# Output projection rescheduled: three two-block products in the second half, with matching weight packing and final-normalisation order

A Trainium2 kernel in Tile, reviewed for correctness before it was run.

## The reference

~~~python
import math
import jax, jax.numpy as jnp
from jax import lax
import numpy as np
D_MODEL = 4096
BATCH = 1
SEQ = 256
DEPTH = 1
MIX_WIDTH = 2 * D_MODEL
D_SSM = MIX_WIDTH // 2
SSM_HEADDIM = 64
SSM_HEADS = D_SSM // SSM_HEADDIM
SSM_GROUPS = 8
SSM_HEADS_PER_GROUP = SSM_HEADS // SSM_GROUPS
SSM_STATE = 128
SSM_CHUNK = 128
D_XBC = D_SSM + 2 * SSM_GROUPS * SSM_STATE
D_LRU = MIX_WIDTH - D_SSM
LRU_BLOCK = 256
LRU_HEADS = D_LRU // LRU_BLOCK
LRU_C = 8.0
CONV_WIDTH = 4
NORM_EPS = 1e-5
DEEPNORM_ALPHA = (2.0 * DEPTH) ** 0.25
DEEPNORM_BETA = (8.0 * DEPTH) ** -0.25
SPLIT_SIZES = (D_SSM, D_XBC, SSM_HEADS, D_LRU, D_LRU)
SPLIT_POINTS = tuple(int(v) for v in np.cumsum(SPLIT_SIZES)[:-1])
D_IN_PROJ = sum(SPLIT_SIZES)
kernel_name = "hymba_style_ssd_rglru_deepnorm"
def _causal_depthwise_conv(u, w, b):
    ch = u.shape[-1]
    y = lax.conv_general_dilated(
        u, w[:, None, :].astype(u.dtype), window_strides=(1,),
        padding=[(w.shape[0] - 1, 0)],
        dimension_numbers=("NWC", "WIO", "NWC"), feature_group_count=ch)
    return y + b.astype(u.dtype)
def _segsum(a):
    t = a.shape[-1]
    a_rep = jnp.broadcast_to(a[..., None], a.shape + (t,))
    strict = jnp.tril(jnp.ones((t, t), dtype=bool), -1)
    seg = jnp.cumsum(jnp.where(strict, a_rep, 0.0), axis=-2)
    lower = jnp.tril(jnp.ones((t, t), dtype=bool))
    return jnp.where(lower, seg, -jnp.inf)
def _ssd_chunked(xh, dt, a, bm, cm):
    bsz, s = xh.shape[0], xh.shape[1]
    nc = s // SSM_CHUNK
    g, r, p, n = SSM_GROUPS, SSM_HEADS_PER_GROUP, SSM_HEADDIM, SSM_STATE
    x = (xh * dt[..., None]).reshape(bsz, nc, SSM_CHUNK, g, r, p)
    a_dt = (dt * a).reshape(bsz, nc, SSM_CHUNK, g, r).transpose(0, 3, 4, 1, 2)
    bm = bm.reshape(bsz, nc, SSM_CHUNK, g, n)
    cm = cm.reshape(bsz, nc, SSM_CHUNK, g, n)
    a_cs = jnp.cumsum(a_dt, axis=-1)
    lmat = jnp.exp(_segsum(a_dt))
    cb = jnp.einsum("bclgn,bcsgn->bgcls", cm, bm)
    y_diag = jnp.einsum("bgcls,bgrcls,bcsgrp->bclgrp", cb, lmat, x)
    decay_states = jnp.exp(a_cs[..., -1:] - a_cs)
    states = jnp.einsum("bclgn,bgrcl,bclgrp->bcgrpn", bm, decay_states, x)
    chunk_tot = jnp.pad(a_cs[..., -1], [(0, 0), (0, 0), (0, 0), (1, 0)])
    decay_chunk = jnp.exp(_segsum(chunk_tot))
    states = jnp.concatenate([jnp.zeros_like(states[:, :1]), states], axis=1)
    prev_states = jnp.einsum("bgrzc,bcgrpn->bzgrpn", decay_chunk, states)[:, :-1]
    y_off = jnp.einsum("bclgn,bcgrpn,bgrcl->bclgrp", cm, prev_states, jnp.exp(a_cs))
    return (y_diag + y_off).reshape(bsz, s, g, r, p)
def _lin_combine(c1, c2):
    a1, b1 = c1
    a2, b2 = c2
    return (a1 * a2, a2 * b1 + b2)
def _hybrid_layer(x, w_in, ssd_conv_w, ssd_conv_b, ssd_dt_bias, ssd_a_log, ssd_d,
                  ssd_norm_w, lru_conv_w, lru_conv_b, lru_wa, lru_ba, lru_wx, lru_bx,
                  lru_lambda, w_out, ln_g, ln_b):
    dtype = x.dtype
    bsz, s, _ = x.shape
    f32 = jnp.float32
    proj = x @ w_in.astype(dtype)
    z, xbc, dt_raw, lx, lg = jnp.split(proj, SPLIT_POINTS, axis=-1)
    xbc = jax.nn.silu(_causal_depthwise_conv(xbc, ssd_conv_w, ssd_conv_b))
    xs, bm, cm = jnp.split(xbc, (D_SSM, D_SSM + SSM_GROUPS * SSM_STATE), axis=-1)
    g, r = SSM_GROUPS, SSM_HEADS_PER_GROUP
    xs_h = xs.astype(f32).reshape(bsz, s, g, r, SSM_HEADDIM)
    bm = bm.astype(f32).reshape(bsz, s, g, SSM_STATE)
    cm = cm.astype(f32).reshape(bsz, s, g, SSM_STATE)
    dt = jax.nn.softplus(dt_raw.astype(f32) + ssd_dt_bias.astype(f32)).reshape(bsz, s, g, r)
    a = -jnp.exp(ssd_a_log.astype(f32)).reshape(g, r)
    y = _ssd_chunked(xs_h, dt, a, bm, cm) + ssd_d.astype(f32).reshape(g, r)[..., None] * xs_h
    y = y.reshape(bsz, s, D_SSM) * jax.nn.silu(z.astype(f32))
    yg = y.reshape(bsz, s, SSM_GROUPS, D_SSM // SSM_GROUPS)
    yg = yg * lax.rsqrt(jnp.mean(yg * yg, axis=-1, keepdims=True) + NORM_EPS)
    ssd_out = (yg.reshape(bsz, s, D_SSM) * ssd_norm_w.astype(f32)).astype(dtype)
    u = _causal_depthwise_conv(lx, lru_conv_w, lru_conv_b)
    ub = u.reshape(bsz, s, LRU_HEADS, LRU_BLOCK)
    gate_r = jax.nn.sigmoid(jnp.einsum("bshi,hij->bshj", ub, lru_wa.astype(dtype)) + lru_ba.astype(dtype))
    gate_i = jax.nn.sigmoid(jnp.einsum("bshi,hij->bshj", ub, lru_wx.astype(dtype)) + lru_bx.astype(dtype))
    gate_r = gate_r.reshape(bsz, s, D_LRU).astype(f32)
    gate_i = gate_i.reshape(bsz, s, D_LRU).astype(f32)
    log_a = -LRU_C * jax.nn.softplus(-lru_lambda.astype(f32)) * gate_r
    a_t = jnp.exp(log_a)
    b_t = jnp.sqrt(-jnp.expm1(2.0 * log_a)) * (gate_i * u.astype(f32))
    _, h = lax.associative_scan(_lin_combine, (a_t, b_t), axis=1)
    lru_out = (h * jax.nn.silu(lg.astype(f32))).astype(dtype)
    mix = jnp.concatenate([ssd_out, lru_out], axis=-1)
    res = (DEEPNORM_ALPHA * x + mix @ w_out.astype(dtype)).astype(f32)
    mu = jnp.mean(res, axis=-1, keepdims=True)
    var = jnp.mean(jnp.square(res - mu), axis=-1, keepdims=True)
    out = (res - mu) * lax.rsqrt(var + NORM_EPS) * ln_g.astype(f32) + ln_b.astype(f32)
    return out.astype(dtype)
def setup_inputs(seed: int = 0) -> dict:
    key = jax.random.key(seed)
    ks = jax.random.split(key, 20)
    f32 = jnp.float32
    L = DEPTH
    x = jax.random.normal(ks[0], (BATCH, SEQ, D_MODEL), f32)
    w_in = jax.random.normal(ks[1], (L, D_MODEL, D_IN_PROJ), f32) * D_MODEL ** -0.5
    ssd_conv_w = jax.random.normal(ks[2], (L, CONV_WIDTH, D_XBC), f32) * CONV_WIDTH ** -0.5
    ssd_conv_b = jax.random.normal(ks[3], (L, D_XBC), f32) * 0.01
    dt0 = jnp.exp(jax.random.uniform(ks[4], (L, SSM_HEADS), f32)
                  * (math.log(0.1) - math.log(0.001)) + math.log(0.001))
    ssd_dt_bias = dt0 + jnp.log(-jnp.expm1(-dt0))
    ssd_a_log = jnp.log(jax.random.uniform(ks[5], (L, SSM_HEADS), f32, 1.0, 16.0))
    ssd_d = 1.0 + 0.01 * jax.random.normal(ks[6], (L, SSM_HEADS), f32)
    ssd_norm_w = 1.0 + 0.01 * jax.random.normal(ks[7], (L, D_SSM), f32)
    lru_conv_w = jax.random.normal(ks[8], (L, CONV_WIDTH, D_LRU), f32) * CONV_WIDTH ** -0.5
    lru_conv_b = jax.random.normal(ks[9], (L, D_LRU), f32) * 0.01
    lru_wa = jax.random.normal(ks[10], (L, LRU_HEADS, LRU_BLOCK, LRU_BLOCK), f32) * LRU_BLOCK ** -0.5
    lru_ba = jax.random.normal(ks[11], (L, LRU_HEADS, LRU_BLOCK), f32) * 0.01
    lru_wx = jax.random.normal(ks[12], (L, LRU_HEADS, LRU_BLOCK, LRU_BLOCK), f32) * LRU_BLOCK ** -0.5
    lru_bx = jax.random.normal(ks[13], (L, LRU_HEADS, LRU_BLOCK), f32) * 0.01
    a_c = jax.random.uniform(ks[14], (L, D_LRU), f32, 0.9, 0.999)
    a_base = a_c ** (1.0 / LRU_C)
    lru_lambda = jnp.log(a_base) - jnp.log1p(-a_base)
    w_out = jax.random.normal(ks[15], (L, MIX_WIDTH, D_MODEL), f32) * (MIX_WIDTH ** -0.5) * DEEPNORM_BETA
    ln_g = 1.0 + 0.01 * jax.random.normal(ks[16], (L, D_MODEL), f32)
    ln_b = 0.01 * jax.random.normal(ks[17], (L, D_MODEL), f32)
    return {"x": x, "w_in": w_in, "ssd_conv_w": ssd_conv_w, "ssd_conv_b": ssd_conv_b,
            "ssd_dt_bias": ssd_dt_bias, "ssd_a_log": ssd_a_log, "ssd_d": ssd_d,
            "ssd_norm_w": ssd_norm_w, "lru_conv_w": lru_conv_w, "lru_conv_b": lru_conv_b,
            "lru_wa": lru_wa, "lru_ba": lru_ba, "lru_wx": lru_wx, "lru_bx": lru_bx,
            "lru_lambda": lru_lambda, "w_out": w_out, "ln_g": ln_g, "ln_b": ln_b}
def reference(x, w_in, ssd_conv_w, ssd_conv_b, ssd_dt_bias, ssd_a_log, ssd_d, ssd_norm_w,
              lru_conv_w, lru_conv_b, lru_wa, lru_ba, lru_wx, lru_bx, lru_lambda,
              w_out, ln_g, ln_b):
    h = x
    for layer in range(DEPTH):
        h = _hybrid_layer(h, w_in[layer], ssd_conv_w[layer], ssd_conv_b[layer],
                          ssd_dt_bias[layer], ssd_a_log[layer], ssd_d[layer],
                          ssd_norm_w[layer], lru_conv_w[layer], lru_conv_b[layer],
                          lru_wa[layer], lru_ba[layer], lru_wx[layer], lru_bx[layer],
                          lru_lambda[layer], w_out[layer], ln_g[layer], ln_b[layer])
    return h
_first_inputs = setup_inputs
def setup_inputs(seed=0):
    import zlib
    import numpy as np
    out = dict(_first_inputs(seed))
    spreads = {}
    factors = {'ssd_conv_b': 8.0,
     'ssd_d': 200.0,
     'ssd_norm_w': 200.0,
     'lru_conv_b': 165.912,
     'lru_ba': 200.0,
     'lru_bx': 200.0,
     'ln_g': 189.288,
     'ln_b': 188.553,
     'lru_wa': 49.992,
     'lru_wx': 28.64,
     'lru_lambda': 40.864,
     'ssd_dt_bias': 6.036,
     'ssd_a_log': 6.057,
     'lru_conv_w': 8.0}
    for name, (base, spread) in spreads.items():
        noise = np.random.default_rng([zlib.crc32(name.encode()), seed]).standard_normal(out[name].shape)
        drawn = base * np.exp(spread * noise) if base else spread * noise
        out[name] = __import__('jax').numpy.asarray(drawn.astype(out[name].dtype))
    for name, factor in factors.items():
        out[name] = (out[name] * factor).astype(out[name].dtype)
    return out
_narrow_inputs = setup_inputs
def setup_inputs(seed=0):
    out = dict(_narrow_inputs(seed))
    wider = {'ssd_dt_bias': 12.0,
     'ssd_a_log': 12.0,
     'ssd_d': 6.11,
     'ssd_norm_w': 6.41,
     'ln_g': 6.46,
     'ln_b': 6.46}
    for name, times in wider.items():
        mean = out[name].mean()
        out[name] = (mean + times * (out[name] - mean)).astype(out[name].dtype)
    return out
_drawn_inputs = setup_inputs
def setup_inputs(seed=0):
    import zlib
    import numpy as np
    out = dict(_drawn_inputs(seed))
    spreads = {}
    factors = {}
    for name, (base, spread) in spreads.items():
        noise = np.random.default_rng([zlib.crc32(name.encode()), seed]).standard_normal(out[name].shape)
        drawn = base * np.exp(spread * noise) if base else spread * noise
        out[name] = __import__('jax').numpy.asarray(drawn.astype(out[name].dtype))
    for name, factor in factors.items():
        out[name] = (out[name] * factor).astype(out[name].dtype)
    return out
~~~

## The kernel before

This version passed the check below.

Parts that the change does not touch are left out, as marked.

~~~python
import contextlib
import math
import concourse.bass as bass
import concourse.tile as tile
from concourse import mybir
F32 = mybir.dt.float32
F32R = mybir.dt.float32r
I32 = mybir.dt.int32
AF = mybir.ActivationFunctionType
ALU = mybir.AluOpType
P = 128
D = 4096
S = 256
KT = D // P
NP = KT // 2
SP = (2, 4, 6, 8, 10, 12)
EPS = 1e-5
ALPHA = 2.0 ** 0.25
LAG = 3
ON_POOL = ((2, 4, 6), (1, 3))
Z0, X0, B0, C0, DT0, LX0, LG0 = 0, 4096, 8192, 9216, 10240, 10304, 14400
LCW, LCB, LBA, LBX, LLAM, SCW, SCB, SNW, MSK, NPK = 0, 128, 160, 192, 224, 256, 448, 496, 528, 534
def body(tc, xT, x, wl, ws, wz, wd, wc, wq, wg, pk, hv, ln_g, ln_b, out):
    nc = tc.nc
    act, dve, pe, pool, dma = nc.scalar, nc.vector, nc.tensor, nc.gpsimd, nc.sync.dma_start
    stack = contextlib.ExitStack()
    with stack:
        ent = stack.enter_context
        con = ent(tc.tile_pool(name="con", bufs=1))
        ap = ent(tc.tile_pool(name="ap", bufs=1))
        wp = ent(tc.tile_pool(name="wp", bufs=1))
        wk_cm = tc.tile_pool(name="wk", bufs=1)
        wk = wk_cm.__enter__()
        ps = ent(tc.tile_pool(name="ps", bufs=1, space=bass.MemoryType.PSUM))
        dram = ent(tc.tile_pool(name="dram", bufs=1, space=bass.MemoryType.DRAM))
        def bank(i, shape=(P, 512), name="acc"):
            return ps.tile(list(shape), F32, name=name, tag=f"b{i}", bufs=1)
        class Small:
            banks, n = (1, 2, 3, 7), 0
            def tile(self, shape, dtype=F32, name="mp"):
                self.n += 1
                return bank(self.banks[self.n % len(self.banks)], shape, name)
        mp = Small()
        pkt = con.tile([P, NPK], F32, name="pkt")
        hvt = con.tile([P, 3, 64], F32, name="hvt")
        ident = con.tile([P, P], F32, name="ident")
        mler = con.tile([P, P], F32R, name="mler")
        mgtr = con.tile([P, P], F32R, name="mgtr")
        mle = mler.bitcast(F32)
        mhalf = con.tile([P, 2], F32, name="mhalf")
        c8 = con.tile([P, 32], F32, name="c8")
        nc8 = con.tile([P, 32], F32, name="nc8")
        dt = con.tile([P, 2, 64], F32, name="dt")
        adh = con.tile([P, 2, 64], F32R, name="adh")
        adl = con.tile([P, 2, 64], F32R, name="adl")
        dec = con.tile([P, 64], F32, name="dec")
        ea = con.tile([P, 64], F32, name="ea")
        na = con.tile([P, 64], F32, name="na")
        def load_consts():
            dma(pkt, pk)
            for i in range(3):
                dma(hvt[:, i, :], hv[i].partition_broadcast(P))
        def make_masks():
            pool.memset(ident, 0.0)
            mle0, mgt = t2k("mle0", [P, P]), t2k("mgt0", [P, P])
            pool.memset(mle0, 1.0)
# ... lines 67 to 141 left out
        def rawtile(shape=(P, 4, 512), name="raw"):
            return wp.tile(list(shape), F32, name=name, tag="raw", bufs=3)
        def hitile(shape=(P, 4, 512)):
            return wp.tile(list(shape), F32R, name="hi", tag="hi", bufs=3)
        def lotile(shape=(P, 4, 512)):
            return wp.tile(list(shape), F32R, name="lo", tag="lo", bufs=3)
# ... lines 148 to 156 left out
        A = [None] * NP
        def newpair(p):
            A[p] = ap.tile([P, 8 if p in SP else 4, 2, P], F32R, name="A", tag=f"A{p}", bufs=1)
# ... lines 160 to 164 left out
        def mtile(shape, dtype=F32, name="ma"):
            return wk.tile(shape, dtype, name=name, tag=tags[1], bufs=tags[2])
# ... lines 167 to 191 left out
        def drain():
            while held:
# ... lines 194 to 197 left out
                tick()
        def cblock(chunks, banks, after, hook=None, sizes=(4,) * 8, only=None, at=(1,)):
            accs = []
            jobs = []
            k0 = 0
            for n in sizes:
                def prep(k0=k0, n=n):
                    raw = rawtile([P, n, 512]) if n > 1 else t2k("w0", [P, 1, 512])
                    dma(raw, chunks[k0 // 4][:, k0 % 4:k0 % 4 + n, :])
                    if only is not None:
                        only(k0, n)
                    return split(raw)
                def mm(ops, k0=k0, n=n):
# ... lines 211 to 213 left out
                    for k in range(n):
# ... lines 215 to 218 left out
                        if kt % 2:
                            if hook is not None:
                                hook(kt // 2)
                        if k in at and k < n - 1:
                            tick()
                k0 += n
                jobs.append((prep, mm, (lambda: after(accs)) if k0 == KT else None))
            return jobs
        def run(jobs):
            for j in jobs:
                unit(*j)
        def sblock(quads, begin, after, hook=None, pre=None):
            b = {}
            final = [False]
            def get(i):
                if i not in b:
# ... lines 235 to 237 left out
            for p in range(NP):
                def prep(p=p):
                    raw = rawtile()
                    dma(raw, quads[p])
                    if p not in SP:
                        return split(raw)
# ... lines 244 to 252 left out
                def mm(ops, p=p):
                    if p == 0 and pre is not None:
                        pre()
                    if p not in SP:
                        hi, lo = ops
                        for i, (nb, sb, h) in enumerate(((2, 0, 0), (4, 1, 0), (3, 0, 1), (8, 1, 1))):
# ... lines 259 to 263 left out
                            if i == 1:
                                tick()
                    else:
                        hd, ld, ht, lt = ops
                        for nb, slot, h, l, i in ((1, 0, hd, ld, 0), (3, 7, hd, ld, 1), (2, 2, hd, ld, 2),
# ... lines 269 to 272 left out
                            if nb == 2:
                                tick()
                    if hook is not None:
                        hook(p)
                    if p == SP[-1]:
                        start(begin(b, final))
                def done():
                    final[0] = True
                    if after is not None:
                        after()
                unit(prep, mm, done if p == NP - 1 else None)
        def t2k(nm, shape=None, dtype=F32):
            return wk.tile(shape or [P, 2, S], dtype, name=nm, tag="t", bufs=tags[0])
# ... lines 286 to 290 left out
        def turn(us, c0):
            p = mp.tile([P, 2, S], F32, name="mp")
# ... lines 293 to 297 left out
        def conv(u, wbase, bbase, stride, chans):
            y = t2k("cv")
            for c in range(2):
                ct = chans[c]
                w = lambda j: pkt[:, wbase + j * stride + ct:wbase + j * stride + ct + 1]
                act.activation(y[:, c, :], u[:, c, :], AF.Identity, bias=pkt[:, bbase + ct:bbase + ct + 1],
                               scale=w(3))
# ... lines 305 to 314 left out
        def gen_l(h, us):
# ... lines 316 to 319 left out
            for g in range(2):
                dma(graw[g], wg[h, :, g])
            uh, ul = t2k("uh", None, F32R), t2k("ul", None, F32R)
            act.copy(uh, u)
            dve.tensor_tensor(out=ul, in0=u, in1=uh.bitcast(F32), op=ALU.subtract)
            yield
            gh = wk.tile([P, 2, 2, 256], F32R, name="gh", tag="y", bufs=1)
# ... lines 327 to 329 left out
            for g in range(2):
                q = wk.tile([P, 2, 256], F32R, name="gl", tag="bc", bufs=2)
# ... lines 332 to 335 left out
            for g in range(2):
                p = mp.tile([P, 2, 256], F32, name="mp")
# ... lines 338 to 358 left out
            if h == 0:
                while not ready:
                    next(pre)
            at, th = t2k("at"), t2k("th")
            for j in range(2):
# ... lines 364 to 382 left out
        mixd = dram.tile([2, NP, P, 2, S], F32, name="mixd")
# ... lines 384 to 393 left out
        def begin_l(h):
            def f(a):
                if h == 0:
                    start(pre)
                heads.append((True, h, gen_l, stage(a, early if h == 1 else None)))
            return f
        def early(nm, shape):
            return mtile(shape, name=nm)
        def gen_ll(h, b, final):
            yield from quadrants(b, final)
            c11, c12, c21, c22 = four
            heads.append((False, h, gen_l, (c11, c21)))
            heads.append((False, h + 1, gen_l, (c12, c22)))
        four = []
        def quadrants(b, final):
            c11, c12, c21 = (mtile([P, 512], name="cc") for _ in range(3))
            c22 = wk.tile([P, 512], F32, name="cc", tag="cc", bufs=1)
# ... lines 411 to 417 left out
            yield
            while not final[0]:
                yield
            for c, nb in ((c11, 2), (c21, 4), (c12, 3), (c22, 8)):
# ... lines 422 to 425 left out
        def load_x(k0, n):
            for k in range(k0, k0 + n, 2):
                m = min(n, 2)
                xr = mtile([P, 2 * m, P])
                dma(xr.rearrange("p a s -> p (a s)").rearrange("p (k s) -> p k s", s=S),
                    xT[k // 4, :, k % 4:k % 4 + m, :])
                if k % 2 == 0:
                    newpair(k // 2)
                split_a(k // 2, k % 2 * 2, xr)
        def gen_dt(a):
# ... lines 436 to 442 left out
            p = mp.tile([P, 2, P], F32, name="mp")
# ... lines 444 to 450 left out
            yield
            fl = lambda t: t.rearrange("p a b -> p (a b)")
            yield from softplus(fl(dt), fl(raw), 128, 1.0)
            dve.scalar_tensor_tensor(out=raw, in0=dt, scalar=-1.0, in1=na.unsqueeze(1).broadcast_to([P, 2, 64]),
# ... lines 455 to 460 left out
            p = mp.tile([P, 2, 64], F32, name="mp")
# ... lines 462 to 467 left out
        def dt_part(p, st):
            if p + 2 < NP:
                st[p + 2] = wk.tile([P, 2, 64], F32, name="dtw", tag="btm", bufs=2)
                dma(st[p + 2], wd[(p + 2) // 4][:, (p + 2) % 4 * 2:(p + 2) % 4 * 2 + 2, :])
            if p == 0:
                mp.banks = (1, 2, 3)
# ... lines 474 to 480 left out
            if -1 <= p < NP - 1:
                r = st.pop(p + 1)
                st["w", p + 1] = w = wk.tile([P, 2, 2, 64], F32R, name="dts", tag="cbm", bufs=2)
# ... lines 484 to 494 left out
            nx = load(0)
            for _ in range(4):
                yield
            for i, p in enumerate(SP):
                xr = nx
                if i + 1 < len(SP):
                    nx = load(i + 1)
                combos(p, xr)
                for _ in range(4):
                    yield
        def head_hook(h):
            def f(p):
                if h == 3 and p == 0:
                    start(gen_xcombos())
                if h == 14 and p >= NP - 2:
                    dt_part(p - NP, dts)
                if h == 15:
                    dt_part(p, dts)
            return f
        def begin_l15(a):
            begin_l(15)(a)
            begin_dt()
        def in_source_order():
            return tc.manual_schedule(engines={mybir.EngineType.DVE, mybir.EngineType.Activation})
        def heads_first():
            while 1 in state.values() or any(not q[0] for q in heads):
                tick()
        both = ((0, 4), (5, 6))
        n = 0
        def accs():
            nonlocal n
            n += 1
            return both[(n - 1) % 2]
        pre = gen_pre()
        first = (1,) * 6 + (2,) * 13
        j0 = cblock(wl[0], accs(), begin_l(0), sizes=first, only=load_x)
        j1 = cblock(wl[1], accs(), begin_l(1), sizes=first)
        run(j for q in zip(j0, j1) for j in q)
        nl = 2
        for h in range(2, 16):
            if h % 4 > 1 or h > 13:
                run(cblock(wl[nl], accs(), begin_l(h) if h < 15 else begin_l15, hook=head_hook(h), at=(0, 2)))
                nl += 1
            elif h % 4 == 0:
                hold[0] = True
                with in_source_order():
                    sblock(wq[7 + h // 4], lambda b, f, h=h: gen_ll(h, b, f), None, pre=heads_first)
                    drain()
        bcs = {}
        def gen_bc(g, us, c0):
            for _ in range(8 if c0 else 1):
                yield
            u = turn(us, c0)
            yield
            y = yield from conv(u, SCW, SCB, 48, (32 + g, 40 + g))
            bc = wk.tile([P, 2, S], F32, name="bc", tag="bc", bufs=2)
            act.activation(bc, y, AF.Silu)
            yield
            p = mp.tile([P, 3, P], F32, name="mp")
            pe.transpose(out=p[:, 2, :], in_=bc[:, 0, 0:P], identity=ident)
            for c in range(2):
                sl = slice(c * P, (c + 1) * P)
                pe.matmul(p[:, c, :], lhsT=bc[:, 0, sl], rhs=bc[:, 1, sl], start=True, stop=True)
            btm = wk.tile([P, P], F32, name="btm", tag="btm", bufs=2)
            act.copy(btm, p[:, 2, :])
            cbm = wk.tile([P, 2, P], F32, name="cbm", tag="cbm", bufs=2)
            dve.tensor_tensor(out=cbm, in0=p[:, 0:2, :], in1=mle.unsqueeze(1).broadcast_to([P, 2, P]), op=ALU.mult)
            bcs[g] = (bc, btm, cbm)
            yield
        def gen_x(g, xb, us, c0, late):
            h0 = 8 * g + 4 * xb
            while late and hold[0]:
                yield
            for _ in range(8 if c0 else 1):
                yield
            u = turn(us, c0)
            yield
            ct = 4 * g + 2 * xb
            xc = yield from conv(u, SCW, SCB, 48, (ct, ct + 1))
            act.activation(xc, xc, AF.Silu)
            yield
            xtp = mp.tile([P, 2, 2, P], F32, name="mp")
            for c in range(2):
                for i in range(2):
                    pe.transpose(out=xtp[:, c, i, :], in_=xc[:, i, c * P:(c + 1) * P], identity=ident)
            yield
            flush(dts["g"])
            while g not in bcs or g and g - 1 not in zdone:
                yield
            bc, btm, cbm = bcs[g]
            y = ytile(g)
            xdt = t2k("xdt", [P, 2, 4, 64])
            xh = xtp.rearrange("p c i (h d) -> p c (i h) d", d=64)
# ... lines 588 to 600 left out
            for c in range(2):
# ... lines 602 to 608 left out
                sp = mp.tile([P, 4, P], F32, name="mp")
                fl = lambda t: t.rearrange("p a b -> p (a b)")
                pe.matmul(fl(sp), lhsT=mgtr, rhs=fl(rh), start=True, stop=False)
                pe.matmul(fl(sp), lhsT=mgtr, rhs=fl(rl), start=False, stop=True)
                L = t2k("L", [P, 4, P])
# ... lines 614 to 618 left out
            yp = mp.tile([P, 2, 4, 64], F32, name="mp")
            sp = mp.tile([P, 2, 256], F32, name="mp")
# ... lines 621 to 634 left out
        def gen_z(g, a, zs=None):
# ... lines 636 to 643 left out
            ss = wk.tile([P, 2], F32, name="ss", tag="ss", bufs=2)
            rs = wk.tile([P, 2], F32, name="rs", tag="rs", bufs=2)
# ... lines 646 to 649 left out
            dve.tensor_scalar(ss, ss, 1.0 / 512, EPS, op0=ALU.mult, op1=ALU.add)
            pool.tensor_tensor(out=rs, in0=ss, in1=mhalf, op=ALU.pow)
            yield
            for sb in range(2):
                yf = y[:, sb].rearrange("p a b -> p (a b)")
                dve.tensor_scalar(yf, yf, rs[:, sb:sb + 1], None, op0=ALU.mult)
            yield
            yield
            for sb in range(2):
                yf = y[:, sb].rearrange("p a b -> p (a b)")
                p = mp.tile([P, 4, P], F32, name="mp")
# ... lines 661 to 669 left out
            zdone.add(g)
        def gen_zz(g, b, final):
            yield from quadrants(b, final)
            c11, c12, c21, c22 = four
            start(gen_z(g, (c11, c21), (c11, c21)))
            start(gen_z(g + 1, (c12, c22), (c12, c22)))
        xg, ys, zdone, late = {g: [] for g in range(8)}, {}, set(), []
        def ytile(g):
            if g not in ys:
                ys[g] = wk.tile([P, 2, 2, 256], F32, name="y", tag="y", bufs=1)
            return ys[g]
        def settle():
            while any(q not in late for q in pend):
                tick()
        def begin_s(parts, last=False):
            def f(a):
                us = stage(a)
                for i, (g, xb) in enumerate(parts):
                    if xb is None:
                        start(gen_bc(g, us, 256 * i))
                    else:
                        xg[g].append(start(gen_x(g, xb, us, 256 * i, last)))
                        if last:
                            late.append(xg[g][-1])
            return f
        def begin_z(g):
            def f(a):
                for q in xg[g]:
                    flush(q)
                start(gen_z(g, a))
            return f
        ma = {}
        def to_lru(p):
            if p == 0:
                ma[0] = load_pair(mixd[1, 0].rearrange("p k s -> p (k s)"))
            if p + 1 < NP:
                ma[p + 1] = load_pair(mixd[1, p + 1].rearrange("p k s -> p (k s)"))
            build(p, ma.pop(p))
        for g in range(0, 8, 2):
            q = g // 2 * 3
            two = g < 6
            seq = [(ws[q], begin_s(((g, None), (g, 0)))), (ws[q + 1], begin_s(((g, 1), (g + 1, None)))),
                   (ws[q + 2], begin_s(((g + 1, 0), (g + 1, 1)), two))]
            if not two:
                seq[2:2] = [(wz[0], begin_z(g))]
                seq.append((wz[1], begin_z(g + 1)))
            for w, f in seq:
                if two and w is seq[2][0]:
                    hold[0] = True
                run(cblock(w, accs(), f, hook=to_lru if not two and w is seq[-1][0] else None))
            if two:
                with in_source_order():
                    sblock(wq[5 + g // 2], lambda b, f, g=g: gen_zz(g, b, f), None, pre=settle)
                    drain()
        spill = dram.tile([8, 2, P, 512], F32, name="spill")
        def gen_combos(half):
            def load(i):
                return load_pair(mixd[half, SP[i]].rearrange("p k s -> p (k s)"))
            nx = load(0)
            for _ in range(4):
                yield
            for i, p in enumerate(SP):
                xr = nx
                if i + 1 < len(SP):
                    nx = load(i + 1)
                combos(p, xr)
                for _ in range(4):
                    yield
        def gen_reload():
            for r in range(8):
                for sb in range(2):
                    reload(r, sb)
                yield
                yield
        def xloads(rs):
            xa = []
            for sb, r in rs:
                xa.append(t2k("xa", [P, 512]))
                pool.dma_start(out=xa[-1], in_=x[r, sb])
            return xa
        def gen_o1(r, a):
            xa = xloads(((0, r), (1, r)))
            yield
            for sb in range(2):
                dve.scalar_tensor_tensor(out=xa[sb], in0=xa[sb], scalar=ALPHA, in1=a[sb],
                                         op0=ALU.mult, op1=ALU.add)
                pool.dma_start(out=spill[r, sb], in_=xa[sb])
                yield
        def sums(b, dst, scale, tile):
            def onto(d, v):
                if scale is None:
                    add(d, d, v)
                else:
                    dve.scalar_tensor_tensor(out=d, in0=d, scalar=scale, in1=v, op0=ALU.mult, op1=ALU.add)
            u, v = tile("u"), tile("v")
            act.copy(v, b[1])
            onto(dst[0], v)
            add(u, v, b[6])
            yield
            add(v, u, b[7])
            add(u, u, b[5])
            yield
            onto(dst[1], u)
            onto(dst[2], v)
            yield
            add(v, v, b[5])
            onto(dst[3], v)
            yield
        def gen_s1(j, b, final):
            xa = xloads(((0, 2 * j), (0, 2 * j + 1), (1, 2 * j), (1, 2 * j + 1)))
            yield
            yield from sums(b, xa, ALPHA, lambda nm: t2k(nm, [P, 512]))
            while not final[0]:
                yield
            for i, nb in ((0, 2), (2, 4), (1, 3), (3, 8)):
                add(xa[i], xa[i], b[nb])
                pool.dma_start(out=spill[2 * j + i % 2, i // 2], in_=xa[i])
            yield
        run(cblock(wc[0], accs(), lambda a: start(gen_o1(0, a)),
                   hook=lambda p: start(gen_combos(1)) if p == 0 else None))
        in_order = in_source_order()
        in_order.__enter__()
        run(cblock(wc[1], accs(), lambda a: start(gen_o1(1, a))))
        def to_ssd(p):
            if p == 0:
# ... lines 795 to 799 left out
        def end_lru():
# ... lines 801 to 804 left out
            fin = wk = ent(tc.tile_pool(name="fin", bufs=1))
            tags[:] = 4, "t", 4
            rg = fin.tile([P, 2, D], F32, name="rg")
            st = fin.tile([P, 2, 8, 6], F32, name="bst", tag="bst", bufs=1)
        for j in range(1, 4):
            sblock(wq[j - 1], lambda b, f, j=j: gen_s1(j, b, f), end_lru if j == 3 else None,
                   hook=to_ssd if j == 3 else None)
        def gen_rows():
            nonlocal R, Q, at
            R, Q, q = (A[SP[i]][:, 4:8, :, :].rearrange("p a b s -> p (a b s)") for i in range(3))
            at = [q[:, i * P:(i + 1) * P].rearrange("p (a b) -> p a b", a=4) for i in range(2)]
            at0 = t2k("at0", [P, 4, 32])
            pool.memset(at0, 0.0)
            pool.memset(at0[:, :, 3:5], 1.0)
            for t in at:
                act.copy(t, at0)
            for q in range(2):
                G = t2k("G", [P, 512])
                pool.memset(G, 0.0)
                for j in range(4):
                    sl = slice(j * 1024 + q * 512, j * 1024 + q * 512 + 512)
                    dma(G[32 * j:32 * j + 3, :], ln_g[sl].partition_broadcast(3))
                    dma(G[32 * j + 3:32 * j + 6, :], ln_b[sl].partition_broadcast(3))
                yield
                yield
                gh, gl = t2k("Gh", [P, 512], F32R), t2k("Gl", [P, 512])
                act.copy(gh, G)
                dve.tensor_tensor(out=gl, in0=G, in1=gh.bitcast(F32), op=ALU.subtract)
                dve.tensor_scalar(gl, gl, pkt[:, MSK + 1:MSK + 2], None, op0=ALU.mult)
                dve.scalar_tensor_tensor(out=R[:, q * 512:q * 512 + 512], in0=gh.bitcast(F32),
                                         scalar=pkt[:, MSK:MSK + 1], in1=gl, op0=ALU.mult, op1=ALU.add)
                yield
        def part(sb, r):
            return rg[:, sb, r * 512:(r + 1) * 512]
        def reload(r, sb):
            pool.dma_start(out=part(sb, r), in_=spill[r, sb])
        def gcol(r):
            gc = t2k("gc", [P, 512])
            pool.dma_start(out=gc, in_=ln_g[r * 512:(r + 1) * 512].partition_broadcast(P))
            return gc
        def evac2(r, sb, a, gc):
            d = part(sb, r)
            add(d, a, d)
            yield
            dve.bn_stats(out=st[:, sb, r, :], in_=d)
            yield
            dve.tensor_tensor(out=d, in0=d, in1=gc, op=ALU.mult)
            yield
        def gen_o2(r, a):
            gc = gcol(r)
            for sb in range(2):
                yield from evac2(r, sb, a[sb], gc)
        def gen_s2(j, b, final):
            rs = [(sb, r) for sb in range(2) for r in (2 * j, 2 * j + 1)]
            dst = [part(sb, r) for sb, r in rs]
            yield from sums(b, dst, None, lambda nm: t2k(nm, [P, 512]))
            gc = [gcol(2 * j), gcol(2 * j + 1)]
            while not final[0]:
                yield
            for i, nb in ((0, 2), (2, 4), (1, 3), (3, 8)):
                add(dst[i], dst[i], b[nb])
            yield
            for i, (sb, r) in enumerate(rs):
                dve.bn_stats(out=st[:, sb, r, :], in_=dst[i])
                dve.tensor_tensor(out=dst[i], in0=dst[i], in1=gc[i % 2], op=ALU.mult)
                yield
        def finish(sb, a, gc):
            def col(nm, n=1, dtype=F32):
                return fin.tile([P, n], dtype, name=nm, tag=nm, bufs=2)
            ev = evac2(7, sb, a, gc)
            next(ev)
            next(ev)
            ag, rs, m = col("ag", 2), col("lrs"), col("lm")
            dve.bn_aggr(out=ag, in_=st[:, sb].rearrange("p a b -> p (a b)"))
            dve.tensor_scalar(rs, ag[:, 1:2], EPS, None, op0=ALU.add)
            pool.tensor_tensor(out=rs, in0=rs, in1=mhalf[:, 0:1], op=ALU.pow)
            next(ev)
            yield
            t = at[sb]
            dve.scalar_tensor_tensor(out=t[:, :, 0:2], in0=ag[:, 0:1].unsqueeze(2).broadcast_to([P, 4, 2]),
                                     scalar=-1.0, in1=rs.unsqueeze(2).broadcast_to([P, 4, 2]),
                                     op0=ALU.mult, op1=ALU.mult)
            dve.scalar_tensor_tensor(out=m, in0=ag[:, 0:1], scalar=-1.0, in1=rs, op0=ALU.mult, op1=ALU.mult)
            dve.tensor_tensor(out=t[:, :, 2], in0=m.broadcast_to([P, 4]), in1=t[:, :, 0].bitcast(F32),
                              op=ALU.subtract)
            yield
            p = mp.tile([P, P], F32, name="mp")
            pe.transpose(out=p, in_=at[sb].rearrange("p a b -> p (a b)").bitcast(F32), identity=ident)
            A6 = []
            for j in range(4):
                A6.append(Q[:, (4 * sb + j) * P:(4 * sb + j + 1) * P])
                if j == 0:
                    dve.tensor_scalar(A6[j], p, pkt[:, MSK + 2 + j:MSK + 3 + j], None, op0=ALU.mult)
                else:
                    act.activation(A6[j], p, AF.Copy, scale=pkt[:, MSK + 2 + j:MSK + 3 + j])
            yield
            for q in range(8):
                sl = slice(q * 512, (q + 1) * 512)
                p = mp.tile([P, 512], F32, name="mp")
                pe.matmul(p, lhsT=A6[q // 2], rhs=R[:, (q % 2) * 512:(q % 2) * 512 + 512], start=True, stop=True)
                if q in ON_POOL[sb]:
                    t = t2k("pc", [P, 512])
                    act.activation(rg[:, sb, sl], rg[:, sb, sl], AF.Copy, scale=rs)
                    act.copy(t, p)
                    pool.tensor_tensor(out=rg[:, sb, sl], in0=rg[:, sb, sl], in1=t, op=ALU.add)
                else:
                    dve.scalar_tensor_tensor(out=rg[:, sb, sl], in0=rg[:, sb, sl], scalar=rs, in1=p,
                                             op0=ALU.mult, op1=ALU.add)
                dma(out[sb * P:(sb + 1) * P, sl], rg[:, sb, sl])
                yield
        def first2(p):
            if p == 0:
                start(gen_combos(0))
                start(gen_reload())
        run(cblock(wc[2], (4, 5), lambda a: start(gen_o2(0, a)), hook=first2))
        run(cblock(wc[3], (0, 6), lambda a: start(gen_o2(1, a))))
        for j in (1, 2):
            sblock(wq[2 + j], lambda b, f, j=j: gen_s2(j, b, f), None)
        run(cblock(wc[4], (4, 5), lambda a: start(gen_o2(6, a)), hook=lambda p: start(gen_rows()) if p == 4 else None))
        kept, tail = {}, {}
        def half(sb, ch, ks=range(4)):
            hi, lo = kept[ch]
            for k in ks:
                kt = ch * 4 + k
                three(tail[sb], kt // 2, kt % 2 * 2 + sb, hi[:, k, :], lo[:, k, :], kt == 0, kt == KT - 1)
        def tail_job(ch):
            def prep():
                raw = rawtile()
                dma(raw, wc[5][ch])
                kept[ch] = split(raw)
            def mm(ops):
                if ch == 0:
                    mp.banks = (1, 2, 3, 4, 5, 7)
                    tail[0], tail[1] = bank(0), bank(6)
                half(0, ch)
                if 0 < ch <= 8 - LAG:
                    tick()
                    half(1, ch - 1)
            return prep, mm
        run(tail_job(ch) for ch in range(8))
        gc7 = gcol(7)
        drain()
        for q in list(pend):
            flush(q)
        def step(f, n):
            for _ in range(n):
                next(f, None)
        f0, f1 = finish(0, tail[0], gc7), finish(1, tail[1], gc7)
        step(f0, 2)
        half(1, 5)
        half(1, 6)
        step(f0, 1)
        half(1, 7, range(2))
        step(f0, 2)
        half(1, 7, range(2, 4))
        step(f1, 1)
        step(f0, 2)
        step(f1, 1)
        step(f0, 5)
        step(f1, 10)
        in_order.__exit__(None, None, None)
def kernel(x, w_in, ssd_conv_w, ssd_conv_b, ssd_dt_bias, ssd_a_log, ssd_d, ssd_norm_w, lru_conv_w, lru_conv_b,
           lru_wa, lru_ba, lru_wx, lru_bx, lru_lambda, w_out, ln_g, ln_b):
    import numpy as np
    import concourse.bacc as bacc
    from concourse.bass_utils import run_bass_kernel_spmd
    def selectors():
        row = np.arange(P) % 32
        sel = [np.isin(row, (0, 2, 3)), np.isin(row, (1, 4))] + [np.arange(P) // 32 == j for j in range(4)]
        return np.stack(sel, axis=1).astype(np.float32)
    def cols(v):
        return np.asarray(v).reshape(-1, P).T
    def chunks(w, n):
        return np.ascontiguousarray(w.reshape(-1, n, P, w.shape[1]).transpose(0, 2, 1, 3))
    x2 = np.asarray(x)[0]
    wi, wt = np.asarray(w_in)[0], np.asarray(w_out)[0]
    def quads(w):
        q = w.reshape(NP, 2, P, 2, 512)
        return np.stack([q[:, k, :, h] for k, h in ((0, 1), (0, 0), (1, 1), (1, 0))], axis=2)
    wl = [chunks(np.concatenate([wi[:, c + 256 * h:c + 256 * (h + 1)] for c in (LG0, LX0)], axis=1), 4)
          for h in (0, 1, 2, 3, 6, 7, 10, 11, 14, 15)]
    wl2 = [quads(np.concatenate([wi[:, c + 256 * h:c + 256 * (h + 1)] for h in (k, k + 1) for c in (LG0, LX0)], axis=1))
           for k in (4, 8, 12)]
    ws = []
    for g in range(0, 8, 2):
        bc = [np.concatenate([wi[:, c + P * q:c + P * (q + 1)] for c in (B0, C0)], axis=1) for q in (g, g + 1)]
        xs = [wi[:, X0 + 256 * q:X0 + 256 * (q + 1)] for q in range(2 * g, 2 * g + 4)]
        ws += [chunks(np.concatenate(q, axis=1), 4) for q in ((bc[0], xs[0]), (xs[1], bc[1]), (xs[2], xs[3]))]
    pk = np.concatenate(
        [cols(np.asarray(lru_conv_w)[0]), cols(lru_conv_b), cols(lru_ba), cols(lru_bx), cols(lru_lambda),
         cols(np.asarray(ssd_conv_w)[0]), cols(ssd_conv_b), cols(ssd_norm_w),
         selectors()], axis=1)
    ins = {
        "xT": chunks(x2.T, 4),
        "x": x2.reshape(2, P, 8, 512).transpose(2, 0, 1, 3),
        "wl": np.stack(wl),
        "ws": np.stack(ws),
        "wz": np.stack([chunks(wi[:, Z0 + 512 * g:Z0 + 512 * (g + 1)], 4) for g in (6, 7)]),
        "wd": chunks(wi[:, DT0:DT0 + 64], 8),
        "wc": np.stack([chunks(wt[D * k:D * (k + 1), 512 * r:512 * (r + 1)], 4)
                        for k, r in ((1, 0), (1, 1), (0, 0), (0, 1), (0, 6), (0, 7))]),
        "wq": np.stack([quads(wt[D * k:D * (k + 1), 1024 * j:1024 * (j + 1)])
                        for k, j in ((1, 1), (1, 2), (1, 3), (0, 1), (0, 2))]
                       + [quads(wi[:, Z0 + 512 * g:Z0 + 512 * (g + 2)]) for g in (0, 2, 4)] + wl2),
        "wg": np.stack([np.asarray(lru_wa)[0], np.asarray(lru_wx)[0]], axis=1)
        .reshape(16, 2, 2, P, 256).transpose(0, 3, 1, 2, 4),
        "pk": np.ascontiguousarray(pk),
        "hv": np.stack([np.asarray(ssd_dt_bias)[0], np.asarray(ssd_a_log)[0], np.asarray(ssd_d)[0]]),
        "ln_g": np.asarray(ln_g)[0],
        "ln_b": np.asarray(ln_b)[0],
    }
    nc = bacc.Bacc("TRN2", target_bir_lowering=False, num_devices=1)
    arrays, args = {}, []
    for name, a in ins.items():
        a = np.ascontiguousarray(a)
        arrays[f"in_{name}"] = a
        args.append(nc.dram_tensor(f"in_{name}", a.shape, mybir.dt.from_np(a.dtype), kind="ExternalInput").ap())
    args.append(nc.dram_tensor("out_0", (S, D), F32, kind="ExternalOutput").ap())
    with tile.TileContext(nc) as tc:
        body(tc, *args)
    r = run_bass_kernel_spmd(nc, [arrays], core_ids=[0])
    return r.results[0]["out_0"].reshape(1, S, D)
~~~

## The change

The second half of the output projection covered its eight 512-column blocks with two single-block passes, two seven-product passes, another single block and a split tail. The change covers blocks 1 to 6 with three seven-product passes, keeping block 0 as a plain pass and block 7 as the tail, which saves matrix work. The host packing of `wq` and `wc` is renumbered, the operand combinations are built at twice the pace because only one plain pass now hides them, and the layer-norm row setup starts when the last seven-product pass ends. The final normalisation also moves some chunks from GpSimd to VectorE and interleaves the two row halves differently.

~~~diff
--- before.py
+++ after.py
@@ -16,9 +16,9 @@
 SP = (2, 4, 6, 8, 10, 12)
 EPS = 1e-5
 ALPHA = 2.0 ** 0.25
 LAG = 3
-ON_POOL = ((2, 4, 6), (1, 3))
+ON_POOL = ((2,), (1, 3, 5))
 Z0, X0, B0, C0, DT0, LX0, LG0 = 0, 4096, 8192, 9216, 10240, 10304, 14400
 LCW, LCB, LBA, LBX, LLAM, SCW, SCB, SNW, MSK, NPK = 0, 128, 160, 192, 224, 256, 448, 496, 528, 534
 def body(tc, xT, x, wl, ws, wz, wd, wc, wq, wg, pk, hv, ln_g, ln_b, out):
     nc = tc.nc
@@ -537,9 +537,9 @@
                 nl += 1
             elif h % 4 == 0:
                 hold[0] = True
                 with in_source_order():
-                    sblock(wq[7 + h // 4], lambda b, f, h=h: gen_ll(h, b, f), None, pre=heads_first)
+                    sblock(wq[8 + h // 4], lambda b, f, h=h: gen_ll(h, b, f), None, pre=heads_first)
                     drain()
         bcs = {}
         def gen_bc(g, us, c0):
             for _ in range(8 if c0 else 1):
@@ -718,9 +718,9 @@
                     hold[0] = True
                 run(cblock(w, accs(), f, hook=to_lru if not two and w is seq[-1][0] else None))
             if two:
                 with in_source_order():
-                    sblock(wq[5 + g // 2], lambda b, f, g=g: gen_zz(g, b, f), None, pre=settle)
+                    sblock(wq[6 + g // 2], lambda b, f, g=g: gen_zz(g, b, f), None, pre=settle)
                     drain()
         spill = dram.tile([8, 2, P, 512], F32, name="spill")
         def gen_combos(half):
             def load(i):
@@ -732,9 +732,9 @@
                 xr = nx
                 if i + 1 < len(SP):
                     nx = load(i + 1)
                 combos(p, xr)
-                for _ in range(4):
+                for _ in range(4 if half else 2):
                     yield
         def gen_reload():
             for r in range(8):
                 for sb in range(2):
@@ -853,13 +853,13 @@
         def gen_o2(r, a):
             gc = gcol(r)
             for sb in range(2):
                 yield from evac2(r, sb, a[sb], gc)
-        def gen_s2(j, b, final):
-            rs = [(sb, r) for sb in range(2) for r in (2 * j, 2 * j + 1)]
+        def gen_s2(r0, b, final):
+            rs = [(sb, r) for sb in range(2) for r in (r0, r0 + 1)]
             dst = [part(sb, r) for sb, r in rs]
             yield from sums(b, dst, None, lambda nm: t2k(nm, [P, 512]))
-            gc = [gcol(2 * j), gcol(2 * j + 1)]
+            gc = [gcol(r0), gcol(r0 + 1)]
             while not final[0]:
                 yield
             for i, nb in ((0, 2), (2, 4), (1, 3), (3, 8)):
                 add(dst[i], dst[i], b[nb])
@@ -916,12 +916,10 @@
             if p == 0:
                 start(gen_combos(0))
                 start(gen_reload())
         run(cblock(wc[2], (4, 5), lambda a: start(gen_o2(0, a)), hook=first2))
-        run(cblock(wc[3], (0, 6), lambda a: start(gen_o2(1, a))))
-        for j in (1, 2):
-            sblock(wq[2 + j], lambda b, f, j=j: gen_s2(j, b, f), None)
-        run(cblock(wc[4], (4, 5), lambda a: start(gen_o2(6, a)), hook=lambda p: start(gen_rows()) if p == 4 else None))
+        for j in range(3):
+            sblock(wq[3 + j], lambda b, f, j=j: gen_s2(2 * j + 1, b, f), (lambda: start(gen_rows())) if j == 2 else None)
         kept, tail = {}, {}
         def half(sb, ch, ks=range(4)):
             hi, lo = kept[ch]
             for k in ks:
@@ -929,9 +927,9 @@
                 three(tail[sb], kt // 2, kt % 2 * 2 + sb, hi[:, k, :], lo[:, k, :], kt == 0, kt == KT - 1)
         def tail_job(ch):
             def prep():
                 raw = rawtile()
-                dma(raw, wc[5][ch])
+                dma(raw, wc[3][ch])
                 kept[ch] = split(raw)
             def mm(ops):
                 if ch == 0:
                     mp.banks = (1, 2, 3, 4, 5, 7)
@@ -959,9 +957,11 @@
         half(1, 7, range(2, 4))
         step(f1, 1)
         step(f0, 2)
         step(f1, 1)
-        step(f0, 5)
+        step(f0, 1)
+        step(f1, 1)
+        step(f0, 4)
         step(f1, 10)
         in_order.__exit__(None, None, None)
 def kernel(x, w_in, ssd_conv_w, ssd_conv_b, ssd_dt_bias, ssd_a_log, ssd_d, ssd_norm_w, lru_conv_w, lru_conv_b,
            lru_wa, lru_ba, lru_wx, lru_bx, lru_lambda, w_out, ln_g, ln_b):
@@ -1001,11 +1001,11 @@
         "ws": np.stack(ws),
         "wz": np.stack([chunks(wi[:, Z0 + 512 * g:Z0 + 512 * (g + 1)], 4) for g in (6, 7)]),
         "wd": chunks(wi[:, DT0:DT0 + 64], 8),
         "wc": np.stack([chunks(wt[D * k:D * (k + 1), 512 * r:512 * (r + 1)], 4)
-                        for k, r in ((1, 0), (1, 1), (0, 0), (0, 1), (0, 6), (0, 7))]),
-        "wq": np.stack([quads(wt[D * k:D * (k + 1), 1024 * j:1024 * (j + 1)])
-                        for k, j in ((1, 1), (1, 2), (1, 3), (0, 1), (0, 2))]
+                        for k, r in ((1, 0), (1, 1), (0, 0), (0, 7))]),
+        "wq": np.stack([quads(wt[D * k:D * (k + 1), 512 * r:512 * (r + 2)])
+                        for k, r in ((1, 2), (1, 4), (1, 6), (0, 1), (0, 3), (0, 5))]
                        + [quads(wi[:, Z0 + 512 * g:Z0 + 512 * (g + 2)]) for g in (0, 2, 4)] + wl2),
         "wg": np.stack([np.asarray(lru_wa)[0], np.asarray(lru_wx)[0]], axis=1)
         .reshape(16, 2, 2, P, 256).transpose(0, 3, 1, 2, 4),
         "pk": np.ascontiguousarray(pk),
~~~

## The check

The check is the build for the chip, then a run in the instruction-level simulator with its race detector on. The run must end, and the outputs must be finite and agree with the reference within bounds. The ways it can end:

A. it passes
B. a data race: two accesses to the same memory (SBUF, PSUM or DRAM) that nothing orders, a PSUM bank conflict among them
C. a semaphore race: a wait that different increments can meet, or an increment or clear that is not ordered with a wait and can change what the wait sees
D. deadlock or hang: instructions wait on each other for ever, whether the build finds the cycle, the simulator stops, or the run times out
E. NaN or inf turns up in an output or on the way
F. wrong values: finite, but they differ from the reference by more than the check allows
G. a read of memory that was never written or still holds another tile's data, or an access out of bounds
H. the build refuses the kernel: no space, an operand or instruction that the hardware rules do not allow, or a check of the builder such as low-precision accumulation
I. the chip stops the program with an error

## The review, before the run

**Weight indices: safe.** `wq` now holds LRU pairs at r=2,4,6, then SSD pairs at r=1,3,5, three z pairs and three `wl2` entries. The users are `wq[j - 1]`, `wq[3 + j]`, `wq[6 + g // 2]` (6,7,8) and `wq[8 + h // 4]` (9,10,11). `wc[2]` is block 0 and `wc[3]` is block 7. `gen_s2(2 * j + 1, ...)` gives blocks 1 to 6 once each.

**Combinations in time: probably safe.** `gen_combos(0)` starts at pair 0 of `wc[2]`. With one tick in `mm` and apparently one per unit, that pass gives about 16 ticks. At two yields per pair the six builds fall on steps 5, 7, 9, 11, 13 and 15, before the first `sblock` reads them. `gen_reload` needs 16 steps alongside.

**PSUM: safe.** The tail takes banks 0 and 6 right after an `sblock` that uses all eight. Bank 6 is read in `sums`. The last quadrant is read in the `add(dst[i], dst[i], b[nb])` loop. Those reads come ahead of the DVE work that depends on the tail's matmuls.

**Overwriting the A combinations: safe.** `gen_rows` reuses `A[SP[i]][:, 4:8]` and starts in `done`, after the last matmul of the pass was emitted. Tile orders the write behind the reads.

**Final steps: safe.** `finish` has 11 yields; `f0` receives 12 steps and `f1` 13. Reassigning `ON_POOL` keeps the same arithmetic.

**Slots of tag `"t"`: least trust.** After `end_lru`, `tags[:] = 4, "t", 4` leaves four slots. DVE and ACT are in strict source order from `in_order.__enter__()` to the end. A fifth live tile that DVE writes first, and whose slot can only be freed by a later DVE instruction, therefore cannot be resolved.

In the last `sblock`, `done` sets `final[0] = True` and at once calls `start(gen_rows())`. From the next tick, `gen_s2` and `gen_rows` advance side by side. `tick` is not shown, but it must interleave: `gen_x` yields while waiting for `zdone`, which a generator started later sets.

- Tick a: `gen_s2` does the four quadrant adds. `gen_rows` takes `at0` and `G`. With the two `gc` tiles that is four, and it fits.
- Tick b: `gen_s2` does i=0. `gen_rows` passes its second yield. `at0` is dead after the ACT copies.
- Tick c: `gen_s2` does i=1. `gen_rows` emits `act.copy(gh, G)` and then `dve.tensor_tensor(out=gl, ...)`.

At tick c, `gc[0]` is still needed at i=2 and `gc[1]` at i=3, because `in1=gc[i % 2]` uses each twice. `G` and `gh` are inputs of the `gl` instruction. That fills all four slots, and `gl` needs a fifth.

The first write of `gl` is a DVE instruction placed before the i=2 multiply. It waits for a slot that only i=2, i=3, itself or another later DVE instruction could free. The DVE order is fixed, so nothing moves and the build should report the cycle.

The relative offset does not depend on how many ticks a unit gives, since both generators begin this phase at the same tick. A slower `sums` would keep the `gc` tiles live even later.

The old version started `gen_rows` at `p == 4` of the `wc[4]` pass, about five ticks later, when `gen_s2` had already used both `gc` tiles. The removed pass supplied that distance. A scheduler that finishes `gen_s2` before stepping `gen_rows` would avoid the clash.

**Numerics:** more blocks go through the seven-product form, with the same split arithmetic already accepted for others. There is little risk.

Chances: A 0.26, B 0.01, C 0.01, D 0.64, E 0.01, F 0.04, G 0.01, H 0.02, I 0.00.

Forecast: D.

## The result

The version deadlocked.

~~~text
DeadlockException: Deadlock detected!
Tile Gl_16936 (needed by I-16938, InstTensorTensor from kernel.py::832) is waiting for a slot of tag 't' of pool 'fin' (bufs=4); all of that tag's slots are held by G_16883, Gh_16935, gc_16840, gc_16842.
Tile raw_17063 (needed by I-17064, InstDMACopy from kernel.py::931) is waiting for a slot of tag 'raw' (without tag= or offset=, a tile's tag is its name) of pool 'wp' (bufs=3); all of that tag's slots are held by raw_16965, raw_17003, raw_17033.
If the tiles on a line above must be live at the same time, raise bufs= for their tag or give some of them another tag.
  line 1023, in kernel: with tile.TileContext(nc) as tc:
~~~

## The repair

A later version passed the same check. Against the failing version:

~~~diff
--- before.py
+++ after.py
@@ -912,34 +912,36 @@
                                              op0=ALU.mult, op1=ALU.add)
                 dma(out[sb * P:(sb + 1) * P, sl], rg[:, sb, sl])
                 yield
         def first2(p):
             if p == 0:
                 start(gen_combos(0))
                 start(gen_reload())
         run(cblock(wc[2], (4, 5), lambda a: start(gen_o2(0, a)), hook=first2))
         for j in range(3):
-            sblock(wq[3 + j], lambda b, f, j=j: gen_s2(2 * j + 1, b, f), (lambda: start(gen_rows())) if j == 2 else None)
+            sblock(wq[3 + j], lambda b, f, j=j: gen_s2(2 * j + 1, b, f), None)
         kept, tail = {}, {}
         def half(sb, ch, ks=range(4)):
             hi, lo = kept[ch]
             for k in ks:
                 kt = ch * 4 + k
                 three(tail[sb], kt // 2, kt % 2 * 2 + sb, hi[:, k, :], lo[:, k, :], kt == 0, kt == KT - 1)
         def tail_job(ch):
             def prep():
                 raw = rawtile()
                 dma(raw, wc[3][ch])
                 kept[ch] = split(raw)
             def mm(ops):
                 if ch == 0:
                     mp.banks = (1, 2, 3, 4, 5, 7)
                     tail[0], tail[1] = bank(0), bank(6)
+                if ch == 2:
+                    start(gen_rows())
                 half(0, ch)
                 if 0 < ch <= 8 - LAG:
                     tick()
                     half(1, ch - 1)
             return prep, mm
         run(tail_job(ch) for ch in range(8))
         gc7 = gcol(7)
         drain()
         for q in list(pend):
~~~

## Which parts matter

Each of these was run through the same check:

- only the part of the repair at lines 937 to 937 (from `half(0, ch)`) of the failing version: deadlocked, as before

## Why

**The fault.** The change starts the row setup from the last seven-product pass: `sblock(wq[3 + j], lambda b, f, j=j: gen_s2(2 * j + 1, b, f), (lambda: start(gen_rows())) if j == 2 else None)`. In `sblock`, `done` first sets `final[0] = True`, which releases `gen_s2` from `while not final[0]`, and then calls that lambda. `gen_s2` and `gen_rows` therefore advance together from the same point. Both take tiles of tag `'t'`, which has four slots since `tags[:] = 4, "t", 4`.

**Order on VectorE.** `in_order.__enter__()` fixes the DVE and Activation order from the second plain pass to the end. Counting from the release, with one step of each generator per tick:

- Tick 1: `gen_s2` does its four quadrant adds. `gen_rows` takes `at0` and the first `G`.
- Tick 2: `gen_s2` does i=0. `gen_rows` only yields, and `at0` is finished after its copies.
- Tick 3: `gen_s2` does i=1. `gen_rows` emits `act.copy(gh, G)` and the subtraction into `gl`.
- Ticks 4 and 5: `gen_s2` does i=2 and i=3, the last multiplies with `in1=gc[i % 2]`.

The waiter comes first in code: the DVE subtraction into `gl`. After it in code come the DVE multiplies that release the two `gc` tiles. The other two slots hold `G` and `gh`, which the subtraction itself reads. The subtraction waits for a fifth slot, and the multiplies wait behind it on VectorE.

The tool names exactly this. `Gl_16936`, needed at line 832, waits for tag `'t'`, held by `G_16883, Gh_16935, gc_16840, gc_16842`. The two `gc` tiles have the lowest numbers, so they were made before `G`.

The second line, about `raw_17063`, concerns `dma(raw, wc[3][ch])` of the tail. All three of its holders carry higher numbers than `Gl`. It is best read as a consequence: tail weights were loaded, but the work that frees them stands behind the blocked subtraction. The body of `split` is left out, so that reading is an inference.

**The repair.** It makes two edits:

- The callback of the last pass becomes `None`, so `gen_rows` no longer runs beside the end of `gen_s2`.
- `if ch == 2: start(gen_rows())` goes into the tail's `mm`.

The second edit was run alone. It deadlocked as before, because the early start was still there. So the second edit does not work without the first.

Removing it alone was not run. It could not be a full repair, because `gen_rows` sets `R`, `Q` and `at`, and `finish` reads them. Both edits belong to the repair, and nothing in it is unrelated.

By the count above, two ticks of delay would put the subtraction behind the i=3 multiply if `gen_s2` is stepped first (not run). The repair's start at `ch == 2` lies some units later.

This cures the cycle for this program, since the `gc` readers come before `gl`. As far as the printed code shows, it does so by spacing alone. No printed line makes `gen_rows` wait for `gen_s2`, so another change of tick counts could bring the cycle back.

**Not settled.** `start`, `tick` and `unit` are left out, so the exact ticks are a reconstruction. A fifth buffer for the tag is the tool's own suggestion. It was not run, and whether it fits in SBUF is not shown.

## On a chip

The build stops, so no program reaches a chip. An order forced through as written would hang there too: the VectorE subtraction would wait for a slot freed only by later VectorE instructions, and the Trainium skill's page "PSUM — Partial Sum Buffer" states that VectorE's queue is strictly first-in, first-out. That rests on the skill page and the code; no chip run is shown.

## The review in hindsight

The review was right in letter and in cause. The deciding step was to count tag `"t"` tick by tick and find four live tiles at "tick c": `G`, `gh` and both `gc` tiles, each of the latter used twice through `in1=gc[i % 2]`. It then noted that `gl` "needs a fifth" on an engine whose order is fixed. The tool lists those same four holders and that same waiter.

It also explained why the old version passed: the removed `wc[4]` pass had supplied the distance. The successful repair restores a distance of that kind.

One sentence is loose. "A slower `sums` would keep the `gc` tiles live even later" passes over the case in which `sums` has not finished at `done`. The `gc` tiles would then not yet be made, and `u` and `v` could hold slots in their place. The printed tile numbers, with both `gc` tiles well below `G`, suggest that this case did not arise.

## What to carry to other kernels

When a pass is removed or merged, look at the background work whose start was hung on it: the pass may have been the only thing keeping two users of one tag apart. Under a fixed engine order, write both generators' steps side by side and count live tiles per tag at each new tile's first write. If all slots are held and each can be freed only by that write's own instruction or by later work on the same engine, the build deadlocks. When moving such a start, remove the old one as well; here, adding the later start alone still deadlocked.
